# A change to a kernel

A Trainium2 kernel in raw Bass. Each change is traced through the code before it is run; then its result is given, and at the end why.

## The inputs

From the reference program:

~~~python
D_MODEL = 1024
BATCH = 1
SEQ = 1024
DEPTH = 1
D_MIX = D_MODEL
HY_WIDTH = D_MIX // 4
LRU_WIDTH = D_MIX // 4
MLA_HEADS = 8
MLA_V_DIM = (D_MIX - HY_WIDTH - LRU_WIDTH) // MLA_HEADS
MLA_NOPE_DIM = MLA_V_DIM
MLA_ROPE_DIM = MLA_V_DIM // 2
MLA_KV_LORA = 4 * MLA_V_DIM
MLA_Q_LORA = 12 * MLA_V_DIM
ROPE_THETA = 10000.0
Q_BLOCK = 128
HY_ORDER = 2
HY_SHORT_CONV = 3
HY_POS_EMB = 33
HY_FILTER_FFN = 64
HY_FAST_DECAY = 0.3
HY_SLOW_DECAY = 1.5
HY_DECAY_TARGET = 1e-2
LRU_BLOCKS = 4
LRU_BLOCK_WIDTH = LRU_WIDTH // LRU_BLOCKS
LRU_CONV = 4
LRU_C = 8.0
N_EXPERTS = 16
EC_CAPACITY_FACTOR = 2
EXPERT_FF = D_MODEL
EPS = 1e-5
IN_SIZES = [(HY_ORDER + 1) * HY_WIDTH, LRU_WIDTH, LRU_WIDTH, MLA_Q_LORA, MLA_KV_LORA, MLA_ROPE_DIM]
N_IN = sum(IN_SIZES)
IN_SPLITS = [int(v) for v in np.cumsum(IN_SIZES)[:-1]]
kernel_name = "hybrid_hyena_rglru_mla_ecmoe_encoder"
F32 = jnp.float32
~~~

The reference program's inputs, by name, type and shape:

~~~text
x: float32 [1, 1024, 1024]
ln_in_g: float32 [1024]
ln_in_b: float32 [1024]
w_in: float32 [1, 1024, 2336]
hy_conv_w: float32 [1, 3, 768]
hy_conv_b: float32 [1, 768]
hy_ffn_w1: float32 [1, 33, 64]
hy_ffn_b1: float32 [1, 64]
hy_sin_f1: float32 [1, 64]
hy_ffn_w2: float32 [1, 64, 64]
hy_ffn_b2: float32 [1, 64]
hy_sin_f2: float32 [1, 64]
hy_ffn_w3: float32 [1, 64, 1024]
hy_skip: float32 [1, 2, 256]
lru_conv_w: float32 [1, 4, 256]
lru_conv_b: float32 [1, 256]
lru_wa: float32 [1, 2, 4, 64, 64]
lru_ba: float32 [1, 2, 256]
lru_wx: float32 [1, 2, 4, 64, 64]
lru_bx: float32 [1, 2, 256]
lru_lambda: float32 [1, 2, 256]
mla_q_norm_g: float32 [1, 768]
mla_w_uq: float32 [1, 768, 768]
mla_kv_norm_g: float32 [1, 256]
mla_w_ukv: float32 [1, 256, 1024]
group_norm_g: float32 [1, 1024]
w_out: float32 [1, 1024, 1024]
ln_mix_g: float32 [1, 1024]
ln_mix_b: float32 [1, 1024]
router_w: float32 [1, 1024, 16]
exp_w_gate: float32 [1, 16, 1024, 1024]
exp_w_up: float32 [1, 16, 1024, 1024]
exp_w_down: float32 [1, 16, 1024, 1024]
ln_ffn_g: float32 [1, 1024]
ln_ffn_b: float32 [1, 1024]
~~~

## The kernel

This version passes the check below. Parts that the changes do not touch are left out, as marked.

~~~python
import numpy as np
import concourse.bass as bass
from concourse import mybir
from contextlib import ExitStack
F32 = mybir.dt.float32
F32R = mybir.dt.float32r
U32 = mybir.dt.uint32
ALU = mybir.AluOpType
ACT = mybir.ActivationFunctionType
AX = mybir.AxisListType
P = 128
D = 1024
T = 1024
# ... lines 14 to 22 left out
NE, CAP = 16, 2 * T // 16
# ... lines 24 to 27 left out
SCALE = float(DQ) ** -0.5
# ... lines 29 to 41 left out
    both = np.tile(np.concatenate([np.eye(DR), rot[0:DR, 0:DR]], axis=1), (P // DR, 1))
# ... lines 43 to 70 left out
def encoder(nc, A, out):
    ctx = ExitStack()
    with ctx:
# ... lines 74 to 77 left out
        psum = ctx.enter_context(nc.psum_tensor("psum", [P, 8 * HALF], F32))
# ... lines 79 to 98 left out
        def bank(b, n=1, p0=0, p1=P):
# ... lines 100 to 124 left out
        idxf_t, gate_t = mem(728, NE), mem(744, NE)
        idx_t = mem(760, NE).bitcast(U32)
        idx_e = mem(704, 4).bitcast(U32)
        gate_e = mem(778, 2)
# ... lines 129 to 205 left out
        best, idxs = mem(10192, 4, CAP, p1=NE2), mem(10704, CAP, p1=NE2).bitcast(U32)
# ... lines 207 to 252 left out
        s_topk, s_idxp, s_idxc = sem("topk_done"), sem("idx_turned"), sem("idx_ready")
        s_wc, s_wcu = [sem(f"expert_w_ld{c}") for c in range(WC)], sem("expert_w_used")
        s_ie, s_xe = sem("expert_idx"), [sem(f"xe_gathered{i}") for i in range(2)]
# ... lines 256 to 268 left out
            def link(ins):
                count[0] += 1
                ins.then_inc(chain, 1)
                eng.wait_ge(chain, count[0])
# ... lines 273 to 488 left out
        def _(pool):
            link = links(pool, s_pool)
            pool.memset(eps, EPS).then_inc(s_eps, 1)
            for nt in range(8):
# ... lines 493 to 497 left out
                pool.tensor_tensor(hf[:, nt, 1, :], fwd, bwd, ALU.subtract).then_inc(s_hab, 1)
# ... lines 499 to 509 left out
            def head_low(h, part):
                pool.wait_ge(s_qkh, 2 * h + 3 + part)
                if part == 0:
                    _, lo, hi = qs[h % 2]
                    pool.tensor_tensor(lo[0:DQ, :], q_at[h // 4][:, h % 4, :], hi[0:DQ, :], ALU.subtract).then_inc(s_qkp, 1)
                else:
                    _, lo, hi = ks[h % 2]
                    pool.tensor_tensor(lo[0:DV, :], k_at[h // 4][:, h % 4, :], hi[0:DV, :], ALU.subtract).then_inc(s_qkp, 1)
# ... lines 518 to 525 left out
                    pool.wait_ge(s_pa, adds_done(n) - 1)
                total = p_pair[q % 2]
                pool.tensor_tensor(total, p_at[:, (n - 1) % 4, :] if opening else total, p_at[:, n % 4, :], ALU.add).then_inc(s_pa, 1)
            OPENS = [sum(SETS[:m]) for m in range(N_SET)]
            for h in range(NH):
                for n in range(TT * h, TT * h + TT):
                    if n % TT not in OPENS and n + 1 < N_UNIT:
                        add_probs(n)
                    if n == 3:
                        head_low(1, 0)
                        head_low(1, 1)
                    if h and h + 1 < NH and n % TT in (1, 3):
                        head_low(h + 1, n % TT // 2)
                    if n in WOUT_AT:
                        k = WOUT_AT.index(n)
                        _, lo, hi = wout[k]
                        pool.wait_ge(s_woh, k + 1)
                        w = wout_in[:, k % 2, :]
                        pool.wait_ge(s_qkp, min(2 * h + 1 + (n % TT >= 3), 2 * NH - 2))
                        pool.tensor_tensor(lo, w, hi, ALU.subtract).then_inc(s_wol, 1)
                    if n in GROUPS_AT:
                        m = GROUPS_AT.index(n)
                        g, c = divmod(m, 2)
                        pool.wait_ge(s_yh, m + 1)
                        pool.tensor_tensor(y_lo[g][:, c, :], (yT_hy, hs)[g][:, c, :], y_hi32[g][:, c, :], ALU.subtract).then_inc(s_yl, 1)
            def heads_out_low(i):
                pool.wait_ge(s_oh, i + 1)
                if i >= 2:
                    pool.wait_ge(s_mix, i - 1)
                pool.tensor_tensor(ya_lo[:, i % 2], yT_at[:, :, P * i:P * i + P], ya_hi32[:, i % 2], ALU.subtract).then_inc(s_ol, 1)
            def add_heads_squares(i):
                pool.wait_ge(s_sq, SUMS + i + 1)
                o = o_sq[:, i % 2]
                link(pool.tensor_tensor(o[:, 0:2], o[:, 0:2], o[:, 2:4], ALU.add))
                pool.tensor_tensor(o[:, 0], o[:, 0], o[:, 1], ALU.add).then_inc(s_sqa, 1)
            def residual(i):
                res = xres[:, i % 2, :]
                pool.wait_ge(s_xh[i % 2], 32 + 16 * (i // 2 + 1))
                link(pool.tensor_tensor(res, res, gin, ALU.mult))
                pool.tensor_tensor(res, res, bin_, ALU.add).then_inc(s_res, 1)
            pool.wait_ge(s_qro, 2)
            pool.memset(rw, 0.0).then_inc(s_zero, 1)
            pool.wait_ge(s_gb, 32)
            residual(0)
            heads_out_low(0)
            heads_out_low(1)
            residual(1)
            add_heads_squares(1)
            for i in range(2, TT):
                residual(i)
                heads_out_low(i)
                add_heads_squares(i)
            def gather_first(e):
                pool.indirect_dma_start(xe[:, e, :], None, x1_dram,
                                        bass.IndirectOffsetOnAxis(ap=idx_t[:, e:e + 1], axis=0)).then_inc(s_xe[e], 16)
            def gather(e, n):
                copied, col = 2 * e + 2, slice(e, e + 1) if isinstance(e, int) else bass.ds(e, 1)
                pool.tensor_copy(idx_e[:, n:n + 1], idx_t[:, col]).then_inc(s_ie, 1)
                pool.tensor_copy(gate_e[:, n % 2:n % 2 + 1], gate_t[:, col]).then_inc(s_ie, 1)
                pool.wait_ge(s_ie, copied)
                if not isinstance(e, int):
                    pool.tensor_tensor(idle[:, 0:1], eps, eps, ALU.add)
                pool.indirect_dma_start(xe[:, n % 2, :], None, x1_dram,
                                        bass.IndirectOffsetOnAxis(ap=idx_e[:, n:n + 1], axis=0)).then_inc(s_xe[n % 2], 16)
            def finish(e, n, more):
                pool.wait_ge(s_yea, e + 1)
                pool.wait_ge(s_yev, e + 1)
                if more:
                    gather(e + 2, (n + 2) % 4)
                if not (isinstance(e, int) and e == 0):
                    pool.wait_ge(s_sc, 16 * e)
                if not isinstance(e, int):
                    pool.tensor_tensor(idle[:, 1:2], eps, eps, ALU.add)
                pool.indirect_dma_start(acc_dram, bass.IndirectOffsetOnAxis(ap=idx_e[:, n:n + 1], axis=0),
                                        ye[:, n % 2, :], None, compute_op=ALU.add).then_inc(s_sc, 16)
            for c in range(WS):
                _, lo, hi = wsplit[c]
                pool.wait_ge(s_whi, c + 1)
                pool.tensor_tensor(flat(lo), wraw[:, c], flat(hi), ALU.subtract).then_inc(s_wlo, 1)
            for i in range(2):
# ... lines 606 to 615 stand in the diff
            with pool.Fori(0, (NE - 4) // 4) as group:
                for i in range(2, 6):
                    finish(4 * group + i, i % 4, True)
            finish(NE - 2, (NE - 2) % 4, False)
            pool.wait_ge(s_gff, 16 * 12 + 48)
            for i in range(TT):
                pool.wait_ge(s_fn, i + 1)
                pool.tensor_tensor(fin[:, i, :], fin[:, i, :], bff, ALU.add).then_inc(s_fo, 1)
        @block.scalar
        def _(act):
            link = links(act, s_act)
            a = act.activation
            def sines(layer):
                for j in range(2):
                    act.wait_ge(s_arg, 2 * layer + j + 1)
                    h = slice(HALF * j, HALF * j + HALF)
                    a((h1, h2)[layer][:, h], warg[:, h], ACT.Sin).then_inc(s_sin, 1)
            def in_root(i):
                act.wait_ge(s_st, i + 1)
                a(sd[:, i % 2:i % 2 + 1], mv[:, i % 2, 1:2], ACT.Sqrt, bias=eps).then_inc(s_sd, 1)
            def x_copy(p, k):
                if k == 0:
                    act.wait_ge(s_xp, 2 * p + 2)
                a(xT[:, k, 256 * p:256 * p + 256], bank(turn_bank(p) + k // 2)[:, 256 * (k % 2):256 * (k % 2) + 256], ACT.Identity,
                  scale=par[:, C_LG + k:C_LG + k + 1], bias=par[:, C_LB + k:C_LB + k + 1]).then_inc(s_xT, 1)
            act.wait_ge(s_eps, 1)
            in_root(0)
            in_root(1)
            act.wait_ge(s_parc, 1)
            for p in range(TT // 2):
                for half in range(2):
                    if 2 * p + 2 + half < TT:
                        in_root(2 * p + 2 + half)
                    for k in range(4 * half, 4 * half + 4):
                        x_copy(p, k)
            def hy_copy(m):
                act.wait_ge(s_ut, 2 * m + 1)
                a(g_hy[:, m // 2, :, 0, P * (m % 2):P * (m % 2) + P],
                  bank(hy_bank(m)).rearrange("p (i c) -> p i c", i=4), ACT.Copy).then_inc(s_uta, 1)
            def hy_centre(m):
                act.wait_ge(s_pj, m + 1)
                if m >= 2:
                    act.wait_ge(s_ut, 2 * m - 2)
                y = bank(proj_bank(m), 2)
                for dst, src in ((u_hy[:, m % 2, 0:HALF], y[:, HALF:]), (reverse(m, 0, HALF), y[:, 0:HALF])):
                    ins = a(dst, src, ACT.Identity, scale=par[:, C_HYW + 6 + m:C_HYW + 7 + m], bias=par[:, C_HYB + m:C_HYB + m + 1])
                ins.then_inc(s_pja, 1)
            hy_centre(0)
            hy_centre(1)
            sines(0)
            hy_copy(0)
            sines(1)
            hy_centre(2)
            hy_copy(1)
            hy_centre(3)
            hy_copy(2)
            hy_centre(4)
            hy_copy(3)
            hy_copy(4)
            hy_centre(5)
            hy_copy(5)
            for jt in range(4):
                act.wait_ge(s_dft, jt + 1)
                if jt:
                    act.wait_ge(s_kf, 4 * jt)
                a(fodd[:, 0, :], bank(spectra_bank(jt) + 1), ACT.Copy).then_inc(s_fodd, 1)
                a(fodd[:, 1, :], bank(spectra_bank(jt) + 3), ACT.Copy).then_inc(s_fodd, 1)
            def x_high(k):
                a(x_hi[k][0], xT[:, k, :], ACT.Copy).then_inc(s_xhi, 1)
            def w_high(i):
                c = chunk_of(i)
                act.wait_ge(*LOADED[c])
                if i >= I_KV:
                    act.wait_ge(s_pj, W_HIGH_FREE[i - I_KV])
                a(w_hi[i - I_LG][0], split_low(i)[1], ACT.Copy).then_inc(s_ph, 1)
            def odd_copies(o):
                for i in range(4):
                    act.wait_ge(s_inv, 4 * o + i + 1)
                    if i or o:
                        act.wait_ge(s_z, 4 * o + i)
# ... lines 696 to 886 left out
                act.wait_ge(s_ssq, ROWS + i + 1)
                a(asd[:, i:i + 1], bank(7)[:, i:i + 1], ACT.Sqrt, scale=1.0 / (NH * DV), bias=eps).then_inc(s_rsd, 1)
            heads_out(0)
            heads_out(1)
            def router_exp(i):
                act.wait_ge(s_rm, i + 1)
                a(aff[:, i % 4, 32 * (i // 4):32 * (i // 4) + NE], bank(6)[:, NE * (i % 2):NE * (i % 2) + NE], ACT.Exp, bias=rmx[:, i % 2:i % 2 + 1],
                  accum_out=rsm[:, i % 2:i % 2 + 1]).then_inc(s_re, 1)
            def x1_copy(i):
                act.wait_ge(s_x1p, 2 * i + 1)
                if i >= 2:
                    act.wait_ge(s_lg, i - 1)
                a(x1T[i % 2][:, 0:HALF], bank(4), ACT.Copy).then_inc(s_x1ta, 1)
            def logit_copy(i):
                act.wait_ge(s_lp, i + 1)
                if i >= 2:
                    act.wait_ge(s_lg, i - 1)
                a(lg_part[:, i % 2, :], bank(7)[:, P + P * (i % 2):2 * P + P * (i % 2)], ACT.Copy).then_inc(s_lc, 1)
            def mix_root(i):
                act.wait_ge(s_st, TT + i + 1)
                a(sd[:, i % 2:i % 2 + 1], mv[:, i % 2, 1:2], ACT.Sqrt, bias=eps).then_inc(s_sd, 1)
            def acc_start(i):
                act.wait_ge(s_x1, x1_count(i))
                if i >= 2:
                    act.wait_ge(s_acst[i % 2], 16 * (i // 2))
                a(accb[:, i % 2, :], x1t[:, i % 2, :], ACT.Copy, scale=ALPHA).then_inc(s_acc, 1)
                act.wait_ge(s_acc, i + 1)
                act.dma_start(acc_tok[:, i, :], accb[:, i % 2, :]).then_inc(s_acst[i % 2], 16)
            for i in range(TT):
                heads_root(i)
                if i >= 2:
                    router_exp(i - 2)
                if i:
                    x1_copy(i - 1)
                    logit_copy(i - 1)
                if i + 2 < TT:
                    heads_out(i + 2)
                mix_root(i)
                if i + 1 < TT:
                    acc_start(i)
            router_exp(TT - 2)
            x1_copy(TT - 1)
            router_exp(TT - 1)
            acc_start(TT - 1)
            def high(e, c):
                act.wait_ge(s_wc[c], 16 * e + 16)
                if not (isinstance(e, int) and WC * e + c < WS):
                    act.wait_ge(s_wcu, WC * e + (c + 1 - WS))
                a(flat(wsplit[c % WS][0]), wraw[:, c], ACT.Copy).then_inc(s_whi, 1)
            def turned(dst, b, bank_, event, n, done):
                act.wait_ge(event, n)
                a(flat(dst[0])[:, HALF * b:HALF * b + HALF], bank(bank_), ACT.Copy).then_inc(done, 1)
            def expert(e, slot, first, last):
                for c in range(WC):
                    ahead = c + WS - 1
                    if (ahead < WC or not last) and not (first and slot == 0 and ahead < WS):
                        high(e + ahead // WC, ahead % WC)
                    if c in (1, 5):
                        act.wait_ge(s_wcu, WC * e + (c + 1))
                        a(sil[:, c // 4, :], bank(c // 2), ACT.Silu).then_inc(s_sil, 1)
                    if c in (5, 8):
                        turned(hidT, c // 8, 4, s_ht, 2 * e + c // 8 + 1, s_hta)
                    if c in (7, 9) and not last:
                        turned(xeT, c // 9, 5, s_xep, 2 * e + 2 + c // 9 + 1, s_xea)
                    if c >= 10 and last:
                        act.wait_ge(s_wcu, WC * e + (c + 1))
                        cols = slice(HALF * (c - 10), HALF * (c - 10) + HALF)
                        a(yef[0][:, cols], bank(c - 4), ACT.Copy, scale=gate_e[:, slot:slot + 1]).then_inc(s_yea, 1)
                    elif c == 10:
                        act.wait_ge(s_wcu, WC * e + 11)
                        if not first:
                            act.wait_ge(s_sc, 16 * e - 16)
                        a(ye[:, slot, 0:HALF], bank(6), ACT.Copy, scale=gate_e[:, slot:slot + 1]).then_inc(s_yea, 1)
            for i in range(2):
                act.wait_ge(s_x1st[i], 16 * TT // 2)
            act.wait_ge(s_lg, TT)
            act.wait_ge(s_mixu, TT)
            act.wait_ge(s_x1, TT + 1)
            for c in range(WS):
                high(0, c)
# ... lines 967 to 972 stand in the diff
                expert(e, 0, False, False)
                expert(e + 1, 1, False, False)
            expert(NE - 2, 0, False, False)
            expert(NE - 1, 1, False, True)
            for i in range(TT):
                act.wait_ge(s_st, 2 * TT + i + 1)
                a(sd[:, i % 2:i % 2 + 1], mv[:, i % 2, 1:2], ACT.Sqrt, bias=eps).then_inc(s_sd, 1)
                act.wait_ge(s_fi, i + 1)
                act.wait_ge(s_fg, i + 1)
                a(fin[:, i, :], fin[:, i, :], ACT.Copy, scale=fin_rstd[:, i:i + 1]).then_inc(s_fn, 1)
        @block.tensor
        def _(pe):
            mm = pe.matmul
            def x_turn(i):
                pe.wait_ge(s_xn, i + 1)
                if i == 2:
                    pe.wait_ge(s_parc, 2)
                if i in (4, 6):
                    pe.wait_ge(s_xT, (8, 24)[i // 6])
                for k in range(KT):
                    c0 = 256 * (k % 2) + P * (i % 2)
                    ins = pe.transpose(bank(turn_bank(i // 2) + k // 2)[:, c0:c0 + P], xr_in[:, i, P * k:P * k + P], ident)
                ins.then_inc(s_xp, 1)
            pe.wait_ge(s_tab, 16)
            x_turn(0)
            pe.wait_ge(s_par, 16 * 16)
            pe.transpose(bank(0)[:, 0:N_PAR], prow, ident[0:N_PAR, 0:N_PAR]).then_inc(s_parT, 1)
            pe.transpose(bank(1, p1=FFN)[:, 0:4], frow, ident[0:4, 0:4]).then_inc(s_parT, 1)
            for i in range(1, TT // 2):
                x_turn(i)
            def project_half(i, j):
                c = chunk_of(i)
                at = PROJ[i][0] - CHUNKS[c][0]
                pe.wait_ge(*LOADED[c])
                for k in range(KT):
                    if i == 0:
                        pe.wait_ge(s_xT, 8 + max(k + 1, 2) + 16 * j)
                    ins = mm(bank(proj_bank(i) + j), win_w[c][:, k, at:at + P], xT[:, k, HALF * j:HALF * j + HALF], start=(k == 0), stop=(k == KT - 1))
                return ins
            project_half(0, 0)
            x_turn(4)
            x_turn(5)
            project_half(1, 0)
            x_turn(6)
            x_turn(7)
            project_half(0, 1).then_inc(s_pj, 1)
            pe.wait_ge(s_tab, 16 * 6)
            for j in range(2):
                mm(bank(6 + j, p1=FFN), w1, pos_t[:, HALF * j:HALF * j + HALF], start=True, stop=True).then_inc(s_fmm, 1)
            project_half(1, 1).then_inc(s_pj, 1)
            def taps_filter(nt):
                if nt == 0:
                    pe.wait_ge(s_sin, 4)
                else:
                    pe.wait_ge(s_hw, nt)
                for d in range(2):
                    ins = mm(bank(6 + d), h2[:, P * nt:P * nt + P], w3[:, HALF * d:HALF * d + HALF], start=True, stop=True)
                ins.then_inc(s_f3, 1)
            def spectra(jt):
                if jt >= 2:
                    pe.wait_ge(s_kf, 4 * (jt - 1))
                for b, mat, part in ((2, fs, 1), (3, fs, 1), (0, fc, 0), (1, fc, 0)):
                    pe.wait_ge(s_hab, 4 + 4 * (b % 2))
                    if jt == 0 and b < 2:
                        pe.wait_ge((s_uta, s_utv)[b], N_HY - 1)
                    if jt == 1 and b < 2:
                        pe.wait_ge((s_uta, s_utv)[b], N_HY)
                    for n in range(4):
                        nt = 4 * (b % 2) + n
                        ins = mm(bank(spectra_bank(jt) + b), mat[:, nt, P * jt:P * jt + P], hf[:, nt, part, :], start=(n == 0), stop=(n == 3))
                    if jt == 0 and b == 0:
                        hy_turn(N_HY - 1)
                ins.then_inc(s_dft, 1)
            def project(i, k0=0, k1=KT):
                c = chunk_of(i)
                c0, w = PROJ[i]
                at = c0 - CHUNKS[c][0]
                before = proj_before(i)
                if k0 == 0:
                    pe.wait_ge(*LOADED[c])
# ... lines 1053 to 1418 left out
            def mix_half(b0, j, k, high, low, first, last):
                out_, cols = bank(b0 + j), slice(HALF * j, HALF * j + HALF)
                mm(out_, high, wout[k][0][:, cols], start=first, stop=False)
                mm(out_, high, wout[k][1][:, cols], start=False, stop=False)
                return mm(out_, low, wout[k][0][:, cols], start=False, stop=last)
            def mix(b0, k, high, low, first, last):
                mix_half(b0, 0, k, high, low, first, last)
                return mix_half(b0, 1, k, high, low, first, last)
# ... lines 1427 to 1476 left out
            pe.wait_ge(s_topk, 1)
            for i in range(4):
                ins = pe.transpose(bank(4)[:, NE2 * i:NE2 * i + NE2], best[:, i, :], ident[0:NE2, 0:NE2])
# ... lines 1480 to 1493 left out
            def expert(e, slot, last):
                zero = isinstance(e, int) and e == 0
                for c in range(WC):
# ... lines 1497 to 1510 left out
                    first, last_k = k0 == 0, k0 + 3
# ... lines 1512 to 1527 left out
            pe.wait_ge(s_idxc, 1)
# ... lines 1529 to 1537 left out
            pe.wait_ge(s_topk, 2)
# ... lines 1539 to 1553 left out
        def _(v):
            link = links(v, s_dve)
            stt, tt, ts = v.scalar_tensor_tensor, v.tensor_tensor, v.tensor_scalar
            def sine_args(layer):
                for j in range(2):
                    w, n = warg[:, HALF * j:HALF * j + HALF], turns[:, HALF * j:HALF * j + HALF]
                    v.wait_ge(s_fmm, 2 * layer + j + 1)
                    link(ts(w, bank(6 + j, p1=FFN), fpar[:, 2 * layer:2 * layer + 1], fpar[:, 2 * layer + 1:2 * layer + 2], ALU.add, ALU.mult))
                    link(ts(n, w, 1.0 / (2.0 * np.pi), MAGIC, ALU.mult, ALU.add))
                    link(ts(n, n, MAGIC, None, ALU.subtract))
                    link(stt(w, n, -TWO_PI_HI, w, ALU.mult, ALU.add))
                    link(stt(w, n, -TWO_PI_LO, w, ALU.mult, ALU.add))
                    ts(w, w, PI_IN, -PI_IN, ALU.min, ALU.max).then_inc(s_arg, 1)
# ... lines 1567 to 1570 left out
            def norm_rows(x, root, inv, mv_):
                link(v.reciprocal(inv, root))
                return ts(x, x, mv_[:, 0:1], inv, ALU.subtract, ALU.mult)
# ... lines 1574 to 1637 left out
            def fold(z):
                tt(pm[:, 0], z[:, :, 0, :], z[:, :, 1, :], ALU.add)
                tt(pm[:, 1], z[:, :, 0, :], z[:, :, 1, :], ALU.subtract).then_inc(s_fold, 1)
# ... lines 1641 to 1643 left out
            for jt in range(4):
                b0 = spectra_bank(jt)
                v.wait_ge(s_fodd, 2 * jt + 2)
                for part in range(2):
                    even, oddp = by_order(bank(b0 + 2 * part)), by_order(fodd[:, part, :])
                    tt(kf[:, :, jt, part, :], even, oddp, ALU.add).then_inc(s_kf, 1)
                    if part == 0:
                        tt(kf[:, :, 4 + jt, part, :], even, oddp, ALU.subtract).then_inc(s_kf, 1)
                    else:
                        tt(kf[:, :, 4 + jt, part, :], oddp, even, ALU.subtract).then_inc(s_kf, 1)
# ... lines 1654 to 1660 left out
            def conv(o, z):
                if o:
                    fold(z)
                for f in range(8):
# ... lines 1665 to 1680 left out
                    tt(y[:, 0:HYW], t1[:, 0:HYW], t2[:, 0:HYW], ALU.subtract)
# ... lines 1682 to 1684 left out
                for i in range(4):
# ... lines 1686 to 1689 left out
                    link(tt(s[:, 1, :], s[:, 1, :], odd, ALU.subtract))
# ... lines 1691 to 1697 left out
            def x_low(k):
# ... lines 1699 to 1703 left out
                tt(x_lo[k], xT[:, k, :], x_hi[k][1], ALU.subtract).then_inc(s_xlo, 1)
            def w_low(i):
                lo, raw = split_low(i)
                v.wait_ge(s_ph, PH0 + i - I_LG + 1)
                tt(lo, raw, w_hi[i - I_LG][1], ALU.subtract).then_inc(s_pl, 1)
# ... lines 1709 to 1714 left out
            for i in range(8):
                zz = zbuf[:, i // 2, i % 2, :]
                ins = ts(zz, zz, hrs[:, i:i + 1], None, ALU.mult)
# ... lines 1718 to 1724 left out
            link(ts(r_, e_, 2.0, None, ALU.add))
# ... lines 1726 to 1728 left out
            link(ts(q_, s2, 1.0 / 19, 1.0 / 17, ALU.mult, ALU.add))
            for k in (15, 13, 11, 9, 7, 5, 3, 1):
                link(tt(q_, q_, s2, ALU.mult))
                link(ts(q_, q_, 1.0 / k, None, ALU.add))
            link(tt(q_, q_, r_, ALU.mult))
            link(ts(r_, par[:, C_LAM:C_LAM + 4], -1.0, 0.0, ALU.mult, ALU.max))
            link(stt(q_, q_, 2.0, r_, ALU.mult, ALU.add))
            ts(sp8, q_, LRU_C, None, ALU.mult)
            ts(nsp8, q_, -LRU_C, None, ALU.mult).then_inc(s_spv, 1)
# ... lines 1738 to 1756 left out
            def latent(i, dst, gcol):
                v.wait_ge(*act_read(i))
                ts(dst, bank(proj_bank(i), 2), gcol, None, ALU.mult).then_inc(s_pjv, 1)
# ... lines 1760 to 1790 left out
            def heads_copy(u):
# ... lines 1792 to 1794 left out
                ts(at[0:DV, (2 * i + 1) % 4, :], bank(heads_bank(u), 2, DV, P), 1.0 if kind == "key" else SCALE, None, ALU.mult).then_inc(s_hpv, 1)
# ... lines 1796 to 1803 left out
            def head_low(h, part):
                v.wait_ge(s_qkh, 1 + part)
                if part == 0:
                    _, lo, hi = qs[h % 2]
                    tt(lo[0:DQ, :], q_at[h // 4][:, h % 4, :], hi[0:DQ, :], ALU.subtract).then_inc(s_qkl, 1)
                else:
                    _, lo, hi = ks[h % 2]
                    tt(lo[0:DV, :], k_at[h // 4][:, h % 4, :], hi[0:DV, :], ALU.subtract).then_inc(s_qkl, 1)
# ... lines 1812 to 1819 left out
            def rotary_low(slot):
                v.wait_ge(s_qkh, 3 + slot)
                _, lo, hi = ks[slot]
                tt(lo[DV:DQ, :], kr[DV:DQ, :], hi[DV:DQ, :], ALU.subtract).then_inc(s_qkl, 1)
# ... lines 1824 to 1881 left out
            o_scale(NH - 1, 0, 0, 256)
            sums_inverse(NH - 1, 2)
            sums_inverse(NH - 1, 3)
            for j, c in ((0, 1), (1, 0), (1, 1)):
                o_scale(NH - 1, j, 256 * c, 256 * c + 256)
            def router_max(i):
                b = i % 2
                v.wait_ge(s_lg, i + 1)
                v.tensor_reduce(rmx[:, b:b + 1], bank(6)[:, NE * b:NE * b + NE], AX.X, ALU.max, negate=True).then_inc(s_rm, 1)
            def router_share(i):
                b = i % 2
                v.wait_ge(s_re, i + 1)
                link(v.reciprocal(rri[:, b:b + 1], rsm[:, b:b + 1]))
                e_ = aff[:, i % 4, 32 * (i // 4):32 * (i // 4) + NE]
                ts(e_, e_, rri[:, b:b + 1], None, ALU.mult).then_inc(s_aff, 1)
            def x1_copy(i):
                v.wait_ge(s_x1p, 2 * i + 2)
                if i >= 2:
                    v.wait_ge(s_lg, i - 1)
                v.tensor_copy(x1T[i % 2][:, HALF:], bank(5)).then_inc(s_x1tv, 1)
            link(v.memset(aff, 0.0))
            for i in range(TT):
                b = i % 2
                x = x1t[:, b, :]
                v.wait_ge(s_mxa, i + 1)
                v.wait_ge(s_res, i + 1)
                if i >= 2:
                    v.wait_ge(s_x1st[b], 16 * (i // 2))
                    v.wait_ge(s_acc, i - 1)
                    v.wait_ge(s_x1p, 2 * (i - 1))
                stt(x, xres[:, b, :], ALPHA, bank(0, 2), ALU.mult, ALU.add).then_inc(s_mxau, 1)
                if i >= 2:
                    router_max(i - 2)
                if i:
                    x1_copy(i - 1)
                v.wait_ge(s_rsd, ROOTS + i + 1)
                v.reciprocal(ars[:, i:i + 1], asd[:, i:i + 1]).then_inc(s_on, 1)
                if i >= 2:
                    router_share(i - 2)
                v.wait_ge(s_on, i + 1)
                v.wait_ge(s_mxau, i + 1)
                if i + 1 < TT:
                    v.wait_ge(s_mix, i + 1)
                    stt(x, bank(2, 2), ars[:, i:i + 1], x, ALU.mult, ALU.add).then_inc(s_mixu, 1)
                    v.wait_ge(s_mixu, i + 1)
                    stats(x, st[:, b, :], mv[:, b, :]).then_inc(s_st, 1)
                    v.wait_ge(s_sd, TT + i + 1)
                    v.wait_ge(s_gb, 64)
                    link(v.reciprocal(rstd[:, b:b + 1], sd[:, b:b + 1]))
                    link(stt(x, x, mv[:, b, 0:1], gmix, ALU.subtract, ALU.mult))
                    stt(x, x, rstd[:, b:b + 1], bmix, ALU.mult, ALU.add).then_inc(s_x1, 1)
            halves = [slice(0, HALF), slice(HALF, D)]
            for j, h in enumerate(halves):
                v.wait_ge(s_mix, TT + j)
                ins = stt(x[:, h], bank(2 + j), ars[:, TT - 1:TT], x[:, h], ALU.mult, ALU.add)
                if j == 0:
                    link(ins)
                    v.bn_stats(st[:, b, 0:6], x[:, h])
                else:
                    ins.then_inc(s_mixu, 1)
                    v.wait_ge(s_mixu, TT)
                    link(v.bn_stats(st[:, b, 6:12], x[:, h]))
            v.bn_aggr(mv[:, b, :], st[:, b, :]).then_inc(s_st, 1)
            v.wait_ge(s_sd, 2 * TT)
            link(v.reciprocal(rstd[:, b:b + 1], sd[:, b:b + 1]))
            router_max(TT - 2)
            for h in halves:
                link(stt(x[:, h], x[:, h], mv[:, b, 0:1], gmix[:, h], ALU.subtract, ALU.mult))
                stt(x[:, h], x[:, h], rstd[:, b:b + 1], bmix[:, h], ALU.mult, ALU.add).then_inc(s_x1, 1)
            router_share(TT - 2)
            x1_copy(TT - 1)
            v.wait_ge(s_afT, 1)
            link(v.tensor_copy(affT[:, 0:3 * P], bank(7, p1=NE2)[:, 0:3 * P]))
            router_max(TT - 1)
            router_share(TT - 1)
            v.wait_ge(s_afT, 2)
            link(v.tensor_copy(affT[:, 3 * P:], bank(7, p1=NE2)[:, 3 * P:]))
            for r in range(CAP // 8):
                top = best[:, 0, 8 * r:8 * r + 8]
                link(v.max(top, affT))
# ... lines 1962 to 1982 stand in the diff
                tt(flat(lo), wraw[:, c], flat(hi), ALU.subtract).then_inc(s_wlo, 1)
            def turned(dst, b, bank_, high_done, n, done):
                v.wait_ge(high_done, n)
                h = slice(HALF * b, HALF * b + HALF)
                tt(flat(dst[1])[:, h], bank(bank_), flat(dst[2])[:, h], ALU.subtract).then_inc(done, 1)
            def expert(e, slot, first, last):
                for c in range(WC):
                    ahead = c + WS - 1
                    if (ahead < WC or not last) and not (first and slot == 0 and ahead < WS):
                        low(e + ahead // WC, ahead % WC)
                    if c in (3, 7):
                        f = c // 4
                        v.wait_ge(s_sil, 2 * e + f + 1)
                        v.wait_ge(s_wcu, WC * e + (c + 1))
                        tt(hid[:, HALF * f:HALF * f + HALF], sil[:, f, :], bank(c // 2), ALU.mult).then_inc(s_hid, 1)
                    if c in (5, 8):
                        turned(hidT, c // 8, 4, s_hta, 2 * e + c // 8 + 1, s_htv)
                    if c in (7, 9) and not last:
                        turned(xeT, c // 9, 5, s_xea, 2 * e + 2 + c // 9 + 1, s_xev)
                    if c == 8 and last:
                        v.wait_ge(s_gff, 16 * 12 + 48)
                        link(v.tensor_copy(idxf_t[:, 0:1], idx_t[:, NE - 1:NE]))
                        ts(picks[:, :], iota, idxf_t[:, 0:1], None, ALU.is_equal).then_inc(s_topk, 1)
                    if c >= 10 and last:
                        v.wait_ge(s_yea, NE - 1 + c - 9)
                        cols = slice(HALF * (c - 10), HALF * (c - 10) + HALF)
                        stt(yef[1][:, cols], bank(c - 4), gate_e[:, slot:slot + 1], yef[2][:, cols], ALU.mult, ALU.subtract).then_inc(s_yev, 1)
                    elif c == 11:
                        v.wait_ge(s_wcu, WC * e + WC)
                        if not first:
                            v.wait_ge(s_sc, 16 * e - 16)
                        ts(ye[:, slot, HALF:], bank(7), gate_e[:, slot:slot + 1], None, ALU.mult).then_inc(s_yev, 1)
# ... lines 2015 to 2020 stand in the diff
                expert(e, 0, False, False)
                expert(e + 1, 1, False, False)
            expert(NE - 2, 0, False, False)
            expert(NE - 1, 1, False, True)
            for i in range(TT):
                x, b = bank(2 * (i % 4), 2), i % 2
                v.wait_ge(s_xf, i + 1)
                stats(x, st[:, b, :], mv[:, b, :]).then_inc(s_st, 1)
                v.wait_ge(s_st, 2 * TT + i + 1)
                stt(fin[:, i, :], x, mv[:, b, 0:1], gff, ALU.subtract, ALU.mult).then_inc(s_fg, 1)
                v.wait_ge(s_sd, 2 * TT + i + 1)
                v.reciprocal(fin_rstd[:, i:i + 1], sd[:, b:b + 1]).then_inc(s_fi, 1)
_INS = ["x", "ln_in_g", "ln_in_b", "w_in", "hy_conv_w", "hy_conv_b", "hy_ffn_w1", "hy_ffn_b1", "hy_sin_f1",
        "hy_ffn_w2", "hy_ffn_b2", "hy_sin_f2", "hy_ffn_w3", "hy_skip", "lru_conv_w", "lru_conv_b", "lru_wa", "lru_ba",
        "lru_wx", "lru_bx", "lru_lambda", "mla_q_norm_g", "mla_w_uq", "mla_kv_norm_g", "mla_w_ukv", "group_norm_g",
        "w_out", "ln_mix_g", "ln_mix_b", "router_w", "exp_w_gate", "exp_w_up", "exp_w_down", "ln_ffn_g", "ln_ffn_b"]
def kernel(**inputs):
    import numpy as _np
    import concourse.bacc as _bacc
    from concourse import mybir as _mybir
    from concourse.bass_utils import run_bass_kernel_spmd as _run
    nc = _bacc.Bacc("TRN2", target_bir_lowering=False, num_devices=1)
    given = {name: _np.ascontiguousarray(inputs[name]) for name in _INS}
    given.update(shape_constants())
    arrays = {f"in_{name}": a for name, a in given.items()}
    aps = {name: nc.dram_tensor(f"in_{name}", a.shape, _mybir.dt.from_np(a.dtype), kind="ExternalInput").ap()
           for name, a in given.items()}
    out = nc.dram_tensor("out_0", (1, T, D), F32, kind="ExternalOutput").ap()
    encoder(nc, aps, out)
    r = _run(nc, [arrays], core_ids=[0])
    return r.results[0]["out_0"]
~~~

## The check

Each version is built for the chip and then run in the instruction-level simulator with its race detector on. The run must end, and the outputs must be finite and agree with the reference within bounds. A version can fail by a data race, a semaphore race, a deadlock, NaN or inf, wrong values, a read of memory that it has not written, or a refusal by the build. The simulator fills memory that was never written with NaN and refuses most reads of bytes that still belong to an earlier tile.

## Change 1, to the kernel above

~~~diff
--- before.py
+++ after.py
@@ -606,10 +606,9 @@
                 pool.wait_ge(s_x1st[i], 16 * TT // 2)
                 pool.wait_ge(s_acst[i], 16 * TT // 2)
             pool.wait_ge(s_idxc, 1)
-            pool.tensor_copy(gate_e, gate_t[:, 0:2]).then_inc(s_ie, 1)
-            pool.wait_ge(s_ie, 1)
             gather_first(0)
             gather_first(1)
+            pool.tensor_copy(gate_e, gate_t[:, 0:2]).then_inc(s_ie, 1)
             pool.tensor_copy(idx_e[:, 0:2], idx_t[:, 0:2]).then_inc(s_ie, 3)
             finish(0, 0, True)
             finish(1, 1, True)
@@ -967,6 +966,7 @@
             act.wait_ge(s_idxc, 1)
             for b in range(2):
                 turned(xeT, b, 4 + b, s_xep, b + 1, s_xea)
+            act.wait_ge(s_ie, 1)
             expert(0, 0, True, False)
             expert(1, 1, True, False)
             with act.Fori(2, NE - 2, 2) as e:
@@ -1962,21 +1962,19 @@
                 link(v.max_index(idxs[:, 8 * r:8 * r + 8], top, affT))
                 if r + 1 < CAP // 8:
                     link(v.match_replace(affT, top, affT, -1.0))
-            link(v.tensor_copy(best[:, 1, :], idxs))
-            for i in range(2):
-                ins = v.tensor_copy(best[:, 2 + i, ::-1], best[:, i, :])
-            ins.then_inc(s_topk, 1)
+            v.tensor_copy(best[:, 1, :], idxs)
+            v.tensor_copy(best[:, 2, ::-1], best[:, 0, :])
+            ts(best[:, 3, ::-1], idxs, float(T // 2), None, ALU.add).then_inc(s_topk, 1)
             v.wait_ge(s_idxp, 1)
             b4 = bank(4)[:, 0:4 * NE2].rearrange("p (i e) -> p i e", i=4)
             lo_a, lo_i = b4[:, 0, 0:NE], b4[:, 1, 0:NE]
             link(v.tensor_copy(pick[:, 0:2, :], b4[:, 2:4, 32:32 + NE]))
             hi_a, hi_i, first = pick[:, 0, :], pick[:, 1, :], pick[:, 2, :]
-            link(ts(hi_i, hi_i, float(T // 2), None, ALU.add))
             tt(first, lo_a, hi_a, ALU.is_ge)
-            link(tt(gate_t, lo_a, hi_a, ALU.max))
-            link(tt(hi_a, lo_i, hi_i, ALU.subtract))
-            link(tt(hi_a, hi_a, first, ALU.mult))
-            tt(idx_t, hi_a, hi_i, ALU.add).then_inc(s_idxc, 1)
+            link(tt(idxf_t, lo_i, hi_i, ALU.subtract))
+            tt(gate_t, lo_a, hi_a, ALU.max)
+            link(tt(idxf_t, idxf_t, first, ALU.mult))
+            tt(idx_t, idxf_t, hi_i, ALU.add).then_inc(s_idxc, 1)
             def low(e, c):
                 v.wait_ge(s_whi, WC * e + (c + 1))
                 _, lo, hi = wsplit[c % WS]
@@ -2015,6 +2013,7 @@
             v.wait_ge(s_wlo, WS)
             for b in range(2):
                 turned(xeT, b, 4 + b, s_xea, b + 1, s_xev)
+            v.wait_ge(s_ie, 1)
             expert(0, 0, True, False)
             expert(1, 1, True, False)
             with v.Fori(2, NE - 2, 2) as e:
~~~

### Trace

1. The hunks in order, without judgement.
 - Pool prologue: `tensor_copy(gate_e, ...)` moves behind `gather_first(0)` and `gather_first(1)`, and `pool.wait_ge(s_ie, 1)` goes. It touches `gate_e`, `idx_e`, `xe`, `s_ie`.
 - Scalar queue: new `act.wait_ge(s_ie, 1)` before `expert(0, ...)`.
 - Vector, end of top-k: the copy into `best[:, 1]` loses its link, `best[:, 3, ::-1]` now comes from `idxs` plus 512, and the later add of 512 to `hi_i` goes.
 - Vector, merge: `idxf_t` replaces `hi_a` as the scratch; the `gate_t` max moves after the subtract and loses its link.
 - Vector: new `v.wait_ge(s_ie, 1)` before `expert(0, ...)`.

2. Count `s_ie`. Before: 1 from the gate copy, then 3 from the index copy, total 4. After: 1, then 3, again 4. `finish(0, 0, True)` calls `gather(2, 2)`, whose `copied` is 2*2+2 = 6 = 4+1+1. `finish(1, 1, True)` calls `gather(3, 3)`: 8. The first loop pass has e=2, gathers expert 4 and waits for 10. The last looped finish is e=13, gathering 15 and waiting for 32 = 2*16. All these totals match.

3. Does the gather still have valid offsets? `gather_first(e)` reads `idx_t[:, e:e + 1]`, not `idx_e`. The writer is `tt(idx_t, ...).then_inc(s_idxc, 1)`, and Pool keeps `pool.wait_ge(s_idxc, 1)` directly ahead. The `x1_dram` waits on `s_x1st[i]` also stay. The removed wait only covered the gate copy for the offsets' purposes.

4. The removed wait also proved that earlier Pool work had finished. Could that work still touch `xe`? The residual, head-low and square-sum results feed the router: `s_res` is waited for by Vector before each `x1t` row, and the last rows precede top-k and so `s_idxc`. The latest Pool arithmetic is `flat(lo), wraw[:, c]`, on `wsplit` and `wraw`, expert 0's weights, which are live beside the gathered rows. The address lines are left out; no printed line puts `xe` over them.

5. Who orders `gate_e` for its readers now? Formerly the wait preceded the gathers, so `s_xe`, the PE work and `s_wcu` carried it. Now a gather may finish first. Scalar reads `gate_e[:, slot:slot + 1]` at c == 10 and Vector at c == 11. Both queues wait for `s_ie` >= 1 before `expert(0)`, and the copy `gate_e, gate_t[:, 0:2]` fills both columns. Experts 0 and 1 are covered. For expert 2, `gather` waits for `copied` before its DMA, so the old path through the gathered rows carries the gate again.

6. Can 1 be met by the wrong increment? The gate copy adds 1 and is issued first; the index copy then adds 3. The Trainium skill's PSUM page calls the GpSimd queue strict FIFO, while its GPSIMD page warns that cores may start the next instruction before others finish the first. An instruction completes only when all eight cores have finished; each core must finish its gate share before taking its index share, so the index copy cannot complete before the gate copy. These two copies have no data dependence on each other. Value 1 therefore means that the gate copy is done, and value 4 implies it too.

7. Is the index copy complete before the scatter? `finish(0)` first runs `gather(2, 2)`, with its wait for 6; reaching 6 needs the 3. The scatter's `idx_e[:, 0:1]` follows. Overwrite of `gate_e[:, 0:1]` by that gather follows `s_yea` and `s_yev` >= 1, after expert 0's reads. Column 1 follows values of 2. No cycle arises: Pool's gate copy needs `s_idxc`, stores and, ahead of them on its queue, `s_whi` from Scalar's first four `high` copies, none of which depend on `expert(0)`.

8. Top-k end. The last `max_index` is linked, so `idxs` and `best[:, 0, :]` have landed. The three writes go to `best[:, 1]`, `best[:, 2]` and `best[:, 3]`, floats 10320, 10448 and 10576 onward; `idxs` starts at 10704. None reads another's output: the old dependence of slot 3 on slot 1 is gone, since the source is now `idxs`. That removes the need for the link.

9. PE waits for `s_topk` >= 1, which sits on the third write. Are the first two visible? The increment fires on completion, and Vector is strict FIFO; its stale-read warning concerns a dependent next operation started without a semaphore. Here the reader is PE behind the completion of the third. The second write was likewise without an increment of its own, and now there are two such.

10. Legality and values. `ts(best[:, 3, ::-1], idxs, float(T // 2), None, ALU.add)` reads uint32 SBUF and writes fp32 SBUF. VectorE converts integers to fp32, exact below 2^24; local indices 0..511 become 512..1023. The immediate is fp32. Every row of slot 3 gets 512, but the merge takes only `b4[:, 2:4, 32:32 + NE]`, the high half. The low half reads slots 0 and 1, which stay unshifted. The reversed step was used by the replaced copy. The 512 is thus added once, before the fp32 transpose, instead of after it.

11. Merge by hand with lo index 17, hi index 700. `first` = 1 when lo wins: (17-700)*1+700 = 17. With `first` = 0: 700. Correct. The subtract has one PSUM input, `lo_i`, and one SBUF input, `hi_i`; so does the max. The rule of at most one PSUM tensor input holds.

12. Dependences in the merge: `pick` is linked before use. `first` is unlinked, but the following linked subtract completes after it, and `first` is read only in the multiply. `idxf_t` is linked before the multiply. The multiply is linked before the final add. `gate_t` is followed by that linked multiply, so it has landed before `s_idxc` rises. The max still sees `hi_a` intact, as nothing writes it now. Bank 4's last read, the max, also precedes `s_idxc`, for which PE waits before reusing it.

13. Does `idxf_t` collide? It is `mem(728, NE)`, floats 728..743; `gate_t` begins at 744, `idx_t` at 760..775, `gate_e` at 778, `idx_e` ends at 707. All 16 columns fit. Its other printed use, `idxf_t[:, 0:1]` in the last expert, comes much later on the same queue. Other placements near 728 are left out.

14. Weighing: the riskiest new access is the read of `gate_e` by Scalar and Vector after the gathers lost their ordering behind the copy. The two `wait_ge(s_ie, 1)` lines close it, backed by the single in-order producer of the semaphore. The 512 shift lands only on the high half. Remaining doubt lies in unseen placements and in the uint32 source operand. The forecast is a pass.

Verdict before the run: it passes the check (chance of passing: 88 in 100).

### Result

The version passed the check. It also gave the right result on a Trainium2 chip.

## Why change 1 passed

A near version failed with a data race:

~~~text
PsumBankConflict: PSUM bank conflict (core 0): PE WRITE(psum) and the earlier DVE READ(psum) both use PSUM bank 4, partitions 0-31, and nothing orders them: the earlier instruction is DVE instruction #657 and engine PE is only synchronized with DVE instructions through #656.
Prior Instruction I-7909 : DVE TensorTensor out=[dt.float32@arena_49_set+744:[[53200, 128], [1, 16]]] in=[dt.float32@psum_set+2048:[[4096, 128], [1, 16]], dt.float32@arena_49_set+10832:[[53200, 128], [1, 16]]] op=AluOpType.max  update:S[idx_ready]++1
[cut]
~~~

From that version to this one:

~~~diff
--- before.py
+++ after.py
@@ -609,5 +609,4 @@
             gather_first(0)
             gather_first(1)
-            pool.wait_ge(s_idxc, 2)
             pool.tensor_copy(gate_e, gate_t[:, 0:2]).then_inc(s_ie, 1)
             pool.tensor_copy(idx_e[:, 0:2], idx_t[:, 0:2]).then_inc(s_ie, 3)
@@ -968,4 +967,5 @@
             for b in range(2):
                 turned(xeT, b, 4 + b, s_xep, b + 1, s_xea)
+            act.wait_ge(s_ie, 1)
             expert(0, 0, True, False)
             expert(1, 1, True, False)
@@ -1973,7 +1973,7 @@
             tt(first, lo_a, hi_a, ALU.is_ge)
             link(tt(idxf_t, lo_i, hi_i, ALU.subtract))
+            tt(gate_t, lo_a, hi_a, ALU.max)
             link(tt(idxf_t, idxf_t, first, ALU.mult))
             tt(idx_t, idxf_t, hi_i, ALU.add).then_inc(s_idxc, 1)
-            tt(gate_t, lo_a, hi_a, ALU.max).then_inc(s_idxc, 1)
             def low(e, c):
                 v.wait_ge(s_whi, WC * e + (c + 1))
@@ -2014,4 +2014,5 @@
             for b in range(2):
                 turned(xeT, b, 4 + b, s_xea, b + 1, s_xev)
+            v.wait_ge(s_ie, 1)
             expert(0, 0, True, False)
             expert(1, 1, True, False)
~~~

The easiest place to break is bank 4. `tt(gate_t, lo_a, hi_a, ALU.max)` reads the transposed top-k rows there through `lo_a`, and PE reuses that bank after its single `pe.wait_ge(s_idxc, 1)`. In this version the max stands before `link(tt(idxf_t, idxf_t, first, ALU.mult))`, and only the later add into `idx_t` raises `s_idxc`. Value 1 therefore means that every bank 4 read in the merge is over.

In the near version the max came after that add and carried a second increment. The message names it exactly: a DVE max with output at 744, `gate_t`, reading `psum_set+2048`, bank 4, with `update:S[idx_ready]++1`. It is #657, while PE is synchronized only through #656, which by the printed order is the add. Pool's `pool.wait_ge(s_idxc, 2)` protected Pool's read of `gate_t` but gave PE nothing.

The deciding rule is that a wait covers the increment it needs and what precedes it on the Vector queue, not a later instruction; the message states this. The Trainium skill's PSUM page adds that two engines on one bank and quadrant at once collide on the chip without arbitration. The near version on a chip: not run.

The trace in hindsight. Step 12 decided it: the max is followed by the linked multiply, and bank 4's last read precedes `s_idxc`, for which PE waits. The trace named the `gate_e` reads as the riskiest access, though the near version broke at the bank 4 read. Recounted: `s_ie` waits of 6, 8, 10 and 32, and `best` slots at 10320, 10448 and 10576, with `idxs` at 10704. Step 4 rested partly on the unseen address of `xe`, and step 13 left placements near 728 open. The simulator pass settles for the check, and the right result on the chip supports for that run, the uint32 source operand and those placements.

To carry over. When a PSUM read moves relative to the instruction that raises a semaphore, check every engine that waits on that semaphore before rewriting the bank, not only the consumer of the read's result.
